# Sliding-window attention: turning the inverse softmax sums with a VectorE block transpose, a second output buffer, and reordered VectorE and TensorE steps

A Trainium2 kernel in raw Bass, reviewed for correctness before it was run.

## The reference

~~~python
import math
import jax, jax.numpy as jnp
from jax import lax
import numpy as np
D_MODEL = 1024
BATCH = 1
SEQ = 512
DEPTH = 2
HEAD_DIM = 64
N_HEADS = D_MODEL // HEAD_DIM
N_KV_HEADS = 4
GRID_W = 64
NA_ROWS_MAX = 8
NA_COLS = 16
WINDOW = 128
BLOCK = 128
N_BUCKETS = 32
MAX_EXACT = 8
MAX_DISTANCE = 128
D_FF = 4 * D_MODEL
N_MIXERS = 2
N_A_LAYERS = (DEPTH + 1) // 2
N_B_LAYERS = DEPTH // 2
EPS = 1e-6
kernel_name = "hybrid_natten_swa_sqrelu_encoder"
def rms_norm(x, g):
    xf = x.astype(jnp.float32)
    y = xf * lax.rsqrt(jnp.mean(xf * xf, axis=-1, keepdims=True) + EPS)
    return (y * g.astype(jnp.float32)).astype(x.dtype)
def t5_bucket(rel):
    half = N_BUCKETS // 2
    rel = jnp.asarray(rel, dtype=jnp.int32)
    base = jnp.where(rel > 0, half, 0)
    n = jnp.abs(rel)
    nf = jnp.maximum(n, 1).astype(jnp.float32)
    large = MAX_EXACT + (jnp.log(nf / MAX_EXACT) / math.log(MAX_DISTANCE / MAX_EXACT)
                         * (half - MAX_EXACT)).astype(jnp.int32)
    large = jnp.minimum(large, half - 1)
    return base + jnp.where(n < MAX_EXACT, n, large)
def neighbourhood_attention(h, w_qkv, rpb, w_o):
    B, S, D = h.shape
    rows = S // GRID_W
    kr = min(NA_ROWS_MAX, rows)
    qkv = jnp.einsum('bsd,de->bse', h, w_qkv).reshape(B, rows, GRID_W, 3, N_HEADS, HEAD_DIM)
    q = qkv[..., 0, :, :] * (HEAD_DIM ** -0.5)
    k = qkv[..., 1, :, :]
    v = qkv[..., 2, :, :]
    cols = np.arange(GRID_W)
    col_start = np.clip(cols - NA_COLS // 2, 0, GRID_W - NA_COLS)
    col_idx = col_start[:, None] + np.arange(NA_COLS)[None, :]
    dc = col_idx - cols[:, None] + (NA_COLS - 1)
    rpb_c = rpb[:, :, dc]
    def row_block(args):
        r, q_r = args
        rs = jnp.clip(r - kr // 2, 0, rows - kr)
        k_rows = lax.dynamic_slice_in_dim(k, rs, kr, axis=1)
        v_rows = lax.dynamic_slice_in_dim(v, rs, kr, axis=1)
        k_win = k_rows[:, :, col_idx]
        v_win = v_rows[:, :, col_idx]
        s = jnp.einsum('bchd,brckhd->bhcrk', q_r, k_win).astype(jnp.float32)
        dr = rs + jnp.arange(kr) - r + (NA_ROWS_MAX - 1)
        bias = jnp.transpose(rpb_c[:, dr], (0, 2, 1, 3))
        s = s + bias[None].astype(jnp.float32)
        p = jax.nn.softmax(s.reshape(B, N_HEADS, GRID_W, kr * NA_COLS), axis=-1)
        p = p.reshape(B, N_HEADS, GRID_W, kr, NA_COLS).astype(v.dtype)
        return jnp.einsum('bhcrk,brckhd->bchd', p, v_win)
    q_rows = jnp.moveaxis(q, 1, 0)
    o = lax.map(row_block, (jnp.arange(rows), q_rows))
    o = jnp.moveaxis(o, 0, 1).reshape(B, S, D)
    return jnp.einsum('bsd,de->bse', o, w_o)
def sliding_window_gqa(h, w_qkv, sinks, rel_table, w_o):
    B, S, D = h.shape
    nb = S // BLOCK
    G = N_HEADS // N_KV_HEADS
    kvd = N_KV_HEADS * HEAD_DIM
    qkv = jnp.einsum('bsd,de->bse', h, w_qkv)
    q = qkv[..., :D].reshape(B, nb, BLOCK, N_KV_HEADS, G, HEAD_DIM) * (HEAD_DIM ** -0.5)
    k = qkv[..., D:D + kvd].reshape(B, S, N_KV_HEADS, HEAD_DIM)
    v = qkv[..., D + kvd:].reshape(B, S, N_KV_HEADS, HEAD_DIM)
    def band(t):
        tp = jnp.pad(t, ((0, 0), (BLOCK, BLOCK), (0, 0), (0, 0)))
        tp = tp.reshape(B, nb + 2, BLOCK, N_KV_HEADS, HEAD_DIM)
        return jnp.concatenate([tp[:, :-2], tp[:, 1:-1], tp[:, 2:]], axis=2)
    kb, vb = band(k), band(v)
    s = jnp.einsum('bnqhgd,bnjhd->bhgnqj', q, kb).astype(jnp.float32)
    rel = (np.arange(3 * BLOCK) - BLOCK)[None, :] - np.arange(BLOCK)[:, None]
    key_pos = np.arange(nb)[:, None] * BLOCK + np.arange(3 * BLOCK)[None, :] - BLOCK
    mask = (np.abs(rel) <= WINDOW)[None] & ((key_pos >= 0) & (key_pos < S))[:, None, :]
    bias = jnp.transpose(rel_table[t5_bucket(rel)], (2, 0, 1)).astype(jnp.float32)
    bias = bias.reshape(N_KV_HEADS, G, 1, BLOCK, 3 * BLOCK)
    s = jnp.where(jnp.asarray(mask), s + bias, jnp.finfo(jnp.float32).min)
    sink = sinks.astype(jnp.float32).reshape(1, N_KV_HEADS, G, 1, 1, 1)
    m = jnp.maximum(jnp.max(s, axis=-1, keepdims=True), sink)
    p = jnp.exp(s - m)
    p = p / (jnp.sum(p, axis=-1, keepdims=True) + jnp.exp(sink - m))
    o = jnp.einsum('bhgnqj,bnjhd->bnqhgd', p.astype(v.dtype), vb).reshape(B, S, D)
    return jnp.einsum('bsd,de->bse', o, w_o)
def squared_relu_mlp(h, w_in, w_out):
    u = jnp.square(jax.nn.relu(jnp.einsum('bsd,df->bsf', h, w_in)))
    return jnp.einsum('bsf,fd->bsd', u, w_out)
def setup_inputs(seed: int = 0) -> dict:
    key = jax.random.key(seed)
    ks = jax.random.split(key, 14)
    f32 = jnp.float32
    D = D_MODEL
    kvd = N_KV_HEADS * HEAD_DIM
    res_scale = (2 * DEPTH) ** -0.5
    return {
        "x": jax.random.normal(ks[0], (BATCH, SEQ, D), f32),
        "mix_norm": 1.0 + 0.01 * jax.random.normal(ks[1], (DEPTH, D), f32),
        "mlp_norm": 1.0 + 0.01 * jax.random.normal(ks[2], (DEPTH, D), f32),
        "final_norm": 1.0 + 0.01 * jax.random.normal(ks[3], (D,), f32),
        "na_w_qkv": jax.random.normal(ks[4], (N_A_LAYERS, D, 3 * D), f32) * D ** -0.5,
        "na_rpb": 0.1 * jax.random.normal(ks[5], (N_A_LAYERS, N_HEADS, 2 * NA_ROWS_MAX - 1, 2 * NA_COLS - 1), f32),
        "na_w_o": jax.random.normal(ks[6], (N_A_LAYERS, D, D), f32) * D ** -0.5 * res_scale,
        "swa_w_qkv": jax.random.normal(ks[7], (N_B_LAYERS, D, D + 2 * kvd), f32) * D ** -0.5,
        "swa_sinks": 0.5 * jax.random.normal(ks[8], (N_B_LAYERS, N_HEADS), f32),
        "swa_w_o": jax.random.normal(ks[9], (N_B_LAYERS, D, D), f32) * D ** -0.5 * res_scale,
        "t5_rel_table": 0.1 * jax.random.normal(ks[10], (N_BUCKETS, N_HEADS), f32),
        "mlp_w_in": jax.random.normal(ks[11], (DEPTH, D, D_FF), f32) * D ** -0.5,
        "mlp_w_out": jax.random.normal(ks[12], (DEPTH, D_FF, D), f32) * D_FF ** -0.5 * res_scale,
    }
def reference(x, mix_norm, mlp_norm, final_norm, na_w_qkv, na_rpb, na_w_o,
              swa_w_qkv, swa_sinks, swa_w_o, t5_rel_table, mlp_w_in, mlp_w_out):
    for i in range(DEPTH):
        j = i // N_MIXERS
        h = rms_norm(x, mix_norm[i])
        if i % N_MIXERS == 0:
            x = x + neighbourhood_attention(h, na_w_qkv[j], na_rpb[j], na_w_o[j])
        else:
            x = x + sliding_window_gqa(h, swa_w_qkv[j], swa_sinks[j], t5_rel_table, swa_w_o[j])
        h = rms_norm(x, mlp_norm[i])
        x = x + squared_relu_mlp(h, mlp_w_in[i], mlp_w_out[i])
    return rms_norm(x, final_norm)
_drawn_inputs = setup_inputs
def setup_inputs(seed=0):
    import zlib
    import numpy as np
    out = dict(_drawn_inputs(seed))
    spreads = {}
    factors = {'mix_norm': 8.0,
     'mlp_norm': 6.749,
     'final_norm': 36.432,
     'na_rpb': 7.66,
     'swa_sinks': 8.0,
     't5_rel_table': 33.43}
    for name, (base, spread) in spreads.items():
        noise = np.random.default_rng([zlib.crc32(name.encode()), seed]).standard_normal(out[name].shape)
        drawn = base * np.exp(spread * noise) if base else spread * noise
        out[name] = __import__('jax').numpy.asarray(drawn.astype(out[name].dtype))
    for name, factor in factors.items():
        out[name] = (out[name] * factor).astype(out[name].dtype)
    return out
~~~

## The kernel before

This version passed the check below.

Parts that the change does not touch are left out, as marked.

~~~python
import numpy as np
from contextlib import ExitStack
import concourse.bass as bass
from concourse import mybir
F32 = mybir.dt.float32
F32R = mybir.dt.float32r
ALU = mybir.AluOpType
ACT = mybir.ActivationFunctionType
P = 128
D, SEQ, FF = 1024, 512, 4096
HD, HEADS, KV = 64, 16, 4
ROWS, COLS = 8, 64
NA_COLS = 16
KT = D // P
PAIRS = HEADS // 2
QT = SEQ // P
BLOCKS = 8
CHUNK = BLOCKS * P
HALF = FF // 2 // P
EPS = 1e-6
LOWEST = -3.0e38
QC = COLS // QT
WC = 32
WIN0 = [min(max(QC * j - NA_COLS // 2, 0), COLS - WC) for j in range(QT)]
U0 = [WIN0[j] - QC * j + NA_COLS for j in range(QT)]
BIASC = 48
RPB_R, RPB_C = 2 * ROWS - 1, 2 * NA_COLS - 1
PITCH = 64
BIAS_RUN = (ROWS - 1) * PITCH + BIASC
SW_FIRST = [0, 4, 1, 2, 3, 5]
SW_BLOCKS = [(0, 2), (0, 3), (1, 3), (2, 2)]
BAND = 3 * P
RELS = 2 * P + 1
T5_W = P - QC + BAND
UNIT = 6 * P
CH_NA, CH_NAO, CH_MLP0 = 0, 24, 32
CH_SW, CH_SWO, CH_MLP1 = 96, 108, 116
CHUNKS = 180
GR_NA, GR_NAO, GR_MLP0, GR_SW, GR_SWO, GR_MLP1 = 0, 24, 32, 80, 92, 100
EARLY = 4
EARLY_BLOCKS = ([(g, k) for g in (0, 1) for k in range(4)]
# ... lines 42 to 44 left out
LAST_OUT = 24
NA_EARLY = [(0, 8), (8, 14), (14, 20)]
SPLIT_AFTER = {0: 5, 2: 6, 4: 7, 6: 8, 7: 9}
UNITS_NA = 2 * PAIRS
TI_NA, TI_MLP0, TI_SW, TI_MLP1 = 0, 16, 48, 58
NORMS = 5
# ... lines 51 to 56 left out
        return At(self.a * n, self.b * n, self.i)
    @property
    def v(self):
        return self.a if self.i is None or self.b == 0 else self.i * self.b + self.a
    @property
    def half(self):
        return At(self.a // 2, self.b // 2, self.i)
    @property
    def odd(self):
        return self.a % 2
def encoder(nc, xT, wstream, gains, rpb, sinks, rel_table, na_mask, onehot, out):
    t5_dram = nc.dram_tensor("t5_shifted", (QC, HEADS, T5_W), F32, kind="Internal").ap()
    rden_dram = nc.dram_tensor("inverse_sums", (2, QT, P), F32, kind="Internal").ap()
    rpb_dram = nc.dram_tensor("rpb_reversed", (HEADS, RPB_R * PITCH), F32, kind="Internal").ap()
    with ExitStack() as ctx:
        def sb(name, shape, dt=F32):
            return ctx.enter_context(nc.sbuf_tensor(name, shape, dt))
        def sem(name):
            return ctx.enter_context(nc.semaphore(name))
        x = sb("x_res", [P, KT, SEQ])
        h_hi, h_lo = sb("h_hi", [P, KT, SEQ], F32R), sb("h_lo", [P, KT, SEQ], F32R)
        w_raw = sb("w_raw", [P, 2, CHUNK])
        w_hi, w_lo = sb("w_hi", [P, 2, CHUNK], F32R), sb("w_lo", [P, 2, CHUNK], F32R)
        u_hi, u_lo = sb("u_hi", [P, HALF, SEQ], F32R), sb("u_lo", [P, HALF, SEQ], F32R)
        k_hi, k_lo = sb("k_hi", [P, 2, SEQ], F32R), sb("k_lo", [P, 2, SEQ], F32R)
        v_parts = sb("v_parts", [P, 8, 2, 2, HD], F32R)
        v_quarters = v_parts[:].rearrange("p n h t d -> p n (h t) d")
        v_hi, v_lo = v_quarters[:, :, 0:4:3, :], v_quarters[:, :, 1:3, :]
        o_raw, o_tok = sb("o_raw", [P, 2, 2, HD]), sb("o_tok", [P, 2, 2, HD])
        pt_parts = sb("pt_parts", [P, 2, 8, P], F32R)
        pt_hi, pt_lo = pt_parts[:, 0, :, :], pt_parts[:, 1, :, :]
        bias = sb("bias_pairs", [P, 2, 2, ROWS * PITCH])
        probs = sb("probs", [P, 2 * UNIT])
        vT = sb("vT", [P, SEQ])
        bias_m = sb("bias_masked", [P, 2, QT, WC, ROWS])
        rpb_pad, rpb_in = sb("rpb_pad", [HEADS, RPB_R, PITCH]), sb("rpb_in", [HEADS, RPB_R, RPB_C])
        onehot_sb = sb("onehot_sb", [32, RELS])
        sqsum = sb("sqsum", [P, SEQ])
        rstd = sb("rstd", [P, SEQ])
        scaled = sb("scaled", [P, 2, SEQ])
        idle_a, idle_b = sb("idle_a", [P, P], F32R), sb("idle_b", [P, SEQ], F32R)
        first_std = sb("first_std", [P, QT])
        ident, ones = sb("ident", [P, P]), sb("ones", [P, P])
        mask = sb("mask", [P, QT, WC])
        gain = sb("gain", [P, NORMS * KT])
        eps, one = sb("eps", [P, 1]), sb("one", [P, 1])
        sink, nsink = sb("sink", [P, HEADS]), sb("nsink", [P, HEADS])
        table = sb("table", [32, HEADS])
        nmax, rsum = sb("nmax", [P, 2, QT]), sb("rsum", [P, 2, QT])
        esink, rden = sb("esink", [P, 2, QT]), sb("rden", [P, 2, 2, 2, 1])
        t5_row = vT[0:HEADS, :]
        last_std = sb("last_std", [P, 2, 2])
        sw_sink, sw_nsink = sb("sw_sink", [P, 2, 2]), sb("sw_nsink", [P, 2, 2])
        acc = [ctx.enter_context(nc.psum_tensor(f"acc{n}", [P, SEQ], F32)) for n in range(2)]
        s_ps = ctx.enter_context(nc.psum_tensor("s_ps", [P, 2, 512], F32))
        pt_ps = ctx.enter_context(nc.psum_tensor("pt_ps", [P, 8, P], F32))
        om_ps = ctx.enter_context(nc.psum_tensor("om_ps", [P, 2, QT, P], F32))
        o_ps, misc_ps = om_ps[:, 0, :, :], om_ps[:, 1, :, :]
        w_landed = [sem("w_landed0"), sem("w_landed1")]
        x_landed = [sem(f"x_landed{k}") for k in range(KT)]
        gain_landed, consts_landed, table_landed = sem("gain_landed"), sem("consts_landed"), sem("table_landed")
        rpb_landed, rpb_stored, t5_stored = sem("rpb_landed"), sem("rpb_stored"), sem("t5_stored")
        na_bias_landed = [sem("na_bias_landed0"), sem("na_bias_landed1")]
# ... lines 120 to 125 left out
        acc_taken = sem("acc_taken")
        early_done = sem("early_done")
        squared, tile_hi, tile_split = sem("squared"), sem("tile_hi"), sem("tile_split")
        x_prepared, h_split, sq_cleared = sem("x_prepared"), sem("h_split"), sem("sq_cleared")
        keys_doubled = sem("keys_doubled")
        idle_made, h_low, first_hi = sem("idle_made"), sem("h_low"), sem("first_hi")
        first_rstd_done, first_rstd_made = sem("first_rstd_done"), sem("first_rstd_made")
        stat_done, std_made, rstd_made = sem("stat_done"), sem("std_made"), sem("rstd_made")
        bias_made, logits_begun = sem("bias_made"), sem("logits_begun")
        scores_done, logits_made, probs_made = sem("scores_done"), sem("logits_made"), sem("probs_made")
        pt_done, pt_hi_made, pt_split, pv_done = sem("pt_done"), sem("pt_hi_made"), sem("pt_split"), sem("pv_done")
        o_added, o_summed, esink_made = sem("o_added"), sem("o_summed"), sem("esink_made")
        rden_stored, rden_landed = sem("rden_stored"), sem("rden_landed")
        vt_done, v_hi_made, v_split = sem("vt_done"), sem("v_hi_made"), sem("v_split")
        den_made, exp_made, na_first_logits = sem("den_made"), sem("exp_made"), sem("na_first_logits")
        o_shifted = sem("o_shifted")
        first_logits, first_queries_hi = sem("first_logits"), sem("first_queries_hi")
        o_hi_made, o_split = sem("o_hi_made"), sem("o_split")
        y_made = sem("y_made")
        last_rstd_done = sem("last_rstd_done")
        half_tokens = [slice(0, SEQ // 2), slice(SEQ // 2, SEQ)]
        last_stats = [[misc_ps[:, 0, 0:1], o_ps[:, 0, 0:1]], [pt_ps[:, 0, 0:1], s_ps[:, 0, 0:1]]]
        last_rstd = [misc_ps[:, 2:4, :], pt_ps[:, 2:4, :]]
        spare_hi, spare_lo = (t[:, 0:2, :].rearrange("p a b -> p (a b)") for t in (u_hi, u_lo))
        first_values = pt_ps[:, 4:8, :].rearrange("p a b -> p (a b)")
        LAST_G = GR_MLP1 + 24 + HALF + KT - 1
        def f32(ap):
            return ap.bitcast(F32)
        def tokens(t):
            return t.rearrange("p (r c) -> p r c", c=COLS)
        def by_column(t):
            return t.rearrange("p (c r) -> p r c", r=ROWS)
        def in_tiles(t):
            return t.rearrange("p (j r c) -> p j r c", j=QT, c=QC)
        def by_tile(t):
            return t.rearrange("p (r j c) -> p j r c", j=QT, c=QC)
# ... lines 162 to 173 left out
        TOP, BOTTOM = slice(0, HD), slice(HD, P)
        na_probs = probs[:, 0:QT * ROWS * WC].rearrange("p (j n) -> p j n", j=QT)
        HEAD_ROWS = (TOP, BOTTOM)
        def q_stack(odd, hh):
            return (u_lo if hh else u_hi)[:, 8 + odd, :]
        def k_stack_hi(kv, hh):
            return (k_lo if hh else k_hi)[:, kv, :]
        def k_stack_lo(kv, hh):
            return u_hi[:, 10 + 2 * kv + hh, :]
        def sw_probs(n, hh):
            blocks = SW_BLOCKS[n][1]
            at = (n % 2) * UNIT + blocks * P * hh
            return probs[:, at:at + blocks * P]
        def first_square(k):
            return probs[:, SEQ * (k % 3):SEQ * (k % 3 + 1)]
        def half_tiles(t, g):
            return by_tile(t)[:, 2 * g:2 * g + 2, :, :]
        def half_blocks(t, hh):
            return t[:, 256 * hh:256 * (hh + 1)]
        sw_v = v_parts[:].rearrange("p n h t d -> p n (h t d)").rearrange("p n (t h d) -> p n t h d", t=2, h=2)
        sw_v_hi, sw_v_lo = sw_v[:, :, 0, :, :], sw_v[:, :, 1, :, :]
        sw_pt = u_lo[:, 10:16, :].rearrange("p a b -> p (a b)").rearrange("p (t b h u q) -> p t b h u q", t=2, b=3, h=2, u=2)
        sw_rden = vT[:].rearrange("p (g n) -> p g n", g=2)
        sw_o = o_tok[:].rearrange("p h j d -> p (h j d)")
        def dens_of(t, g):
            return t[:, g, :, :, :].rearrange("p a b c -> p (a b c)")
        def sw_pt_part(t, n):
            first, blocks = SW_BLOCKS[n]
            first -= n // 2
            return sw_pt[:, t, first:first + blocks, :, n % 2, :].rearrange("p b h q -> p (b h) q")
        def sw_unit_by(p, n, by):
            return p + (n + by) // 4, (n + by) % 4
        def sw_bank(g):
            return misc_ps if g else o_ps
        def sw_unit(p, n):
            return p * 4 + (UNITS_NA + n)
        block = ctx.enter_context(nc.Block())
        @block.sync
        def _(sp):
            def load_weights(c, place=None):
                if c.a >= 2 or c.b:
                    sp.wait_ge(w_split, (c + -1).v)
                sp.dma_start(w_raw[:, c.odd, :], wstream[c.v if place is None else place]).then_inc(w_landed[c.odd], 16)
            def turn_inverse(p, g):
                sp.wait_ge(den_made, (p * 4 + (HEADS + 2 * g + 2)).v)
                if p.a >= 1:
                    sp.wait_ge(o_summed, (p * 2 + (HEADS - 1 + g)).v)
                sp.dma_start(rden_dram[g].rearrange("t q -> q t"), dens_of(rden, g), allow_slow_non_contiguous=True).then_inc(rden_stored, 16)
                sp.wait_ge(rden_stored, (p * 32 + 16 * (g + 1)).v)
                for hh in range(2):
                    sp.dma_start(sw_rden[HEAD_ROWS[hh], g, :], rden_dram[g, 2 * hh:2 * hh + 2, :].rearrange("t q -> (t q)").partition_broadcast(HD)
                                 ).then_inc(rden_landed, 16)
            def sw_step(m, before=True):
                if before:
                    turn_inverse(m + -2, 1)
                load_weights(m + (CH_SW + 7))
                turn_inverse(m + -1, 0)
            load_weights(At(0))
            for k in range(2):
                sp.dma_start(x[:, k, :], xT[k]).then_inc(x_landed[k], 16)
            sp.dma_start(rpb_in[:], rpb).then_inc(rpb_landed, 16)
            load_weights(At(1))
            for k in range(2, KT):
                sp.dma_start(x[:, k, :], xT[k]).then_inc(x_landed[k], 16)
            load_weights(At(2))
            load_weights(At(3))
            with sp.Fori(2, CH_SW // 2) as i:
                for n in range(2):
                    load_weights(At(n, 2, i))
# ... lines 243 to 252 left out
            for k in range(KT):
                sp.wait_ge(y_made, k + 1)
                sp.dma_start(out[k][:, half_tokens[0]], x[:, k, half_tokens[0]]).then_inc(y_stored, 16)
            for k in range(0, KT, 2):
                sp.wait_ge(y_made, KT + k + 2)
                sp.dma_start(out[k:k + 2, :, half_tokens[1]].rearrange("k p t -> p k t"),
                             x[:, k:k + 2, half_tokens[1]]).then_inc(y_stored, 16)
            sp.wait_ge(y_stored, 16 * (KT + KT // 2))
        @block.gpsimd
        def _(pool):
# ... lines 263 to 325 left out
            for q in range(QC):
                pool.dma_start(t5_dram[q], t5_row[:, QC - 1 - q:QC - 1 - q + T5_W]).then_inc(t5_stored, 16)
            pool.wait_ge(bias_made, HEADS)
            pool.wait_ge(t5_stored, 16 * QC)
            pool.wait_ge(nsink_made, 1)
# ... lines 331 to 349 left out
        def _(pe):
# ... lines 351 to 356 left out
            def u_tile(k):
                return u_hi[:, k, :], u_lo[:, k, :]
            def part(c, g, tile, ks, k0=0, first=True, last=True, taken=False, bank=None, weights=None):
                hi, lo = weights or (w_hi[:, c.odd, :], w_lo[:, c.odd, :])
                bank = acc[g.odd][:] if bank is None else bank
# ... lines 362 to 371 left out
            ALL = range(BLOCKS)
            def early_part(ch, gr, heads_before, start, stop):
                heads = 0
                for n in range(start, stop):
# ... lines 376 to 382 left out
                    if 2 * (k + 1) > heads:
                        heads = 2 * (k + 1)
                        pe.wait_ge(o_split, heads_before + heads)
                    bank = acc[g][:] if g < 2 else s_ps[:, g - 2, :]
                    odd = (ch + c) % 2
# ... lines 388 to 392 left out
            def statistics(n):
                pe.wait_ge(h_split, KT * (n + 1))
                nc.tensor.matmul(flat(misc_ps[:]), ones[:], sqsum[:], start=True, stop=True).then_inc(stat_done, 1)
            def keep_busy(count):
                for _ in range(count):
# ... lines 398 to 429 left out
            def head_products(dst, queries, keys):
# ... lines 431 to 436 left out
                return ins
            def na_scores(p, g):
                unit = p * 2 + g
                if unit.a >= 1:
# ... lines 441 to 480 left out
            def na_step(m, dense=True):
                p, c, g = m + -1, m * 3 + CH_NA, m * 3 + GR_NA
                def dense_part(n, first=0, last=KT):
                    if dense:
                        part(c + n, g + n, h_tile, ALL[first:last])
                    else:
                        start, stop = NA_EARLY[n]
                        early_part(CH_NAO, GR_NAO, 0, start + first, min(start + last, stop))
                pe.wait_ge(tile_split, (p * 2 + (TI_NA + 2)).v)
                na_scores(p, 0)
                dense_part(0, 0, KT - 2)
                na_v_blocks(p, 0)
                dense_part(0, KT - 2, KT)
                na_transpose(p, 0)
                na_v_blocks(p, 1)
                na_scores(p, 1)
                dense_part(1)
                na_values(p, 0)
                na_transpose(p, 1)
                dense_part(2)
                na_values(p, 1)
            def output_projection(ch, gr, heads_before, start, with_table):
                early_part(ch, gr, heads_before, start, LAST_OUT)
                if with_table:
                    pe.wait_ge(table_landed, 16 * 2)
                    outputs_read(At(UNITS_NA))
                    nc.tensor.matmul(flat(misc_ps[:])[0:HEADS, 0:RELS], table[:], onehot_sb[:], start=True,
                                     stop=True).then_inc(t5_product, 1)
                early_part(ch, gr, heads_before, LAST_OUT, len(EARLY_BLOCKS))
                for n in range(2):
                    pe.wait_ge(acc_taken, gr + n + 1)
                    part(At(ch + EARLY + n), At(gr + EARLY + n), u_tile, ALL, taken=True)
                for n in range(2, 4):
                    part(At(ch + EARLY + n), At(gr + EARLY + n), u_tile, ALL)
# ... lines 515 to 598 left out
            def sw_values(p, g):
                pe.wait_ge(pt_split, (sw_unit(p, 2 * g + 1) + 1).v)
                pe.wait_ge(o_summed, (p * 2 + (HEADS - 1 + g)).v)
                dst = flat(sw_bank(g)).rearrange("p (h u q) -> p h u q", h=2, u=2)
                def products(b, units, start=False, stop=False):
# ... lines 604 to 611 left out
                products(only, slice(1 - g, 2 - g))
                products(both[1], slice(0, 2), stop=True).then_inc(pv_done, 2)
            def sw_v_blocks(kv):
                pe.wait_ge(acc_taken, GR_SW + 2 * kv + 3)
                if kv:
                    pe.wait_ge(v_split, UNITS_NA + 1)
                transpose_v([vT[:, b * P:(b + 1) * P] for b in range(QT)])
            def sw_step(m, before=True, last=None):
                p, c, g = m + -1, m + (CH_SW + 4), m + (GR_SW + 4)
                def dense_part(n):
# ... lines 622 to 677 left out
        def _(act):
            def split_weights(c):
                if c.a >= 2:
                    act.wait_ge(w_used, (c + -1).v)
                act.wait_ge(w_landed[c.odd], ((c.half + 1) * 16).v)
                nc.scalar.copy(w_hi[:, c.odd, :], w_raw[:, c.odd, :]).then_inc(w_hi_made, 1)
            def prepare_x(n, k, landed):
                tile = k + KT * n
# ... lines 686 to 702 left out
            def first_deviation():
# ... lines 704 to 706 left out
                act.wait_ge(first_rstd_done, 1)
                nc.scalar.copy(rstd[:], flat(misc_ps[:])).then_inc(first_rstd_made, 1)
            def first_tiles():
                act.wait_ge(w_landed[0], 16 * 2)
                nc.scalar.copy(spare_hi, w_raw[:, 0, :]).then_inc(w_hi_made, 1)
                first_deviation()
                split_weights(At(3))
# ... lines 714 to 716 left out
            def tile_high(g, e, dst, square=None, order=None):
# ... lines 718 to 722 left out
                if order is not None:
                    dst, src = order[0](dst), order[1](src)
                nc.scalar.copy(dst, src).then_inc(tile_hi, 1)
            def queries_high(m):
                first = m.a == 0 and m.b == 0
                act.wait_ge(acc_taken, GR_SW + 2 if first else (m + (GR_SW + 5)).v)
                src = scaled[:, 1 if first else m.odd, :]
                nc.scalar.copy(q_stack(m.odd, 0)[TOP, :], src[TOP, :]).then_inc(first_queries_hi, 1)
                nc.scalar.copy(q_stack(m.odd, 1)[BOTTOM, :], src[BOTTOM, :]).then_inc(tile_hi, 1)
            def keys_high(kv):
                act.wait_ge(acc_taken, GR_SW + 3 * kv + 1)
# ... lines 734 to 738 left out
            def v_high(batch, dst):
                act.wait_ge(vt_done, (batch + 1).v)
                nc.scalar.copy(dst, misc_ps[:].rearrange("p n (h d) -> p n h d", h=2)).then_inc(v_hi_made, 1)
            def exponent(src, slot, i):
                return nc.scalar.activation(src, src, ACT.Exp, bias=nmax[:, slot, i:i + 1], scale=-1.0,
                                            accum_out=rsum[:, slot, i:i + 1])
            def pt_high(unit, blocks):
                act.wait_ge(pt_done, (unit + 1).v)
                nc.scalar.copy(pt_hi[:, 0:blocks, :], pt_ps[:, 0:blocks, :]).then_inc(pt_hi_made, 1)
            def na_o_shift(p, g):
                unit = p * 2 + g
# ... lines 750 to 752 left out
                nc.scalar.copy(o_far[TOP, :, :], om_ps[BOTTOM, :, 0, :])
                nc.scalar.copy(o_far[BOTTOM, :, :], om_ps[TOP, :, 2, :]).then_inc(o_shifted, 1)
            def na_o_high(p, g):
                unit = p * 2 + g
                act.wait_ge(o_summed, (unit + 1).v)
                nc.scalar.copy(half_tiles(u_hi[:, p.v, :], g),
                               o_t.rearrange("p j (r c) -> p j r c", c=QC)).then_inc(o_hi_made, 1)
            def na_exp(p, g):
                unit = p * 2 + g
# ... lines 762 to 767 left out
            def na_normalise(p, g):
                unit = p * 2 + g
                act.wait_ge(den_made, (unit + 1).v)
                for i in range(4):
                    ins = nc.scalar.activation(na_probs[:, i, :], na_probs[:, i, :], ACT.Copy,
                                               scale=rden[:, g, i // 2, i % 2, :])
                ins.then_inc(probs_made, 1)
            def na_step(m, dense=True, before=True):
                p, c, g = m + -1, m * 3 + CH_NA, m * 3 + GR_NA
                if before:
# ... lines 778 to 862 left out
            def sw_sinks(p, g):
                if g == 0:
                    act.wait_ge(sinks_placed, (p + 1).v)
                for hh in range(2):
                    s = slice(2 * hh, 2 * hh + 2)
                    ins = nc.scalar.activation(esink[:, g, s], nmax[:, g, s], ACT.Exp, bias=sw_sink[:, p.odd, hh:hh + 1])
                ins.then_inc(esink_made, 1)
            def sw_pt_high(p, n):
                act.wait_ge(pt_done, (sw_unit(p, n) + 1).v)
                nc.scalar.copy(sw_pt_part(0, n), pt_ps[:, 0:2 * SW_BLOCKS[n][1], :]).then_inc(pt_hi_made, 1)
            def sw_o_high(p, g):
                act.wait_ge(o_summed, (p * 2 + (HEADS + g + 1)).v)
                nc.scalar.copy(half_blocks(u_hi[:, p.v, :], g), sw_o).then_inc(o_hi_made, 1)
            def sw_step(m, before=True, dense=True):
                p = m + -1
                for n in range(4):
                    if before or n >= 1:
                        sw_pt_high(*sw_unit_by(p, n, -1))
                    if n == 0 and before:
                        sw_o_high(p + -1, 0)
                    if n == 2 and dense:
                        queries_high(m)
                    sw_exp(p, n, 0)
                    sw_exp(p, n, 1)
                    if n == 1:
                        sw_sinks(p, 0)
                    if n == 2 and before:
                        sw_o_high(p + -1, 1)
                    if n == 3:
# ... lines 892 to 939 left out
        def _(dve):
# ... lines 941 to 946 left out
            def finish_x(n, k):
                tile = k + KT * n
                dve.wait_ge(x_prepared, (tile + 1).v)
                if n < NORMS - 1:
                    nc.vector.scalar_tensor_tensor(out=h_lo[:, k.v, :], in0=x[:, k.v, :],
                                                   scalar=gain[:, bass.ds(tile.v, 1)], in1=f32(h_hi[:, k.v, :]),
                                                   op0=ALU.mult, op1=ALU.subtract).then_inc(h_low, 1)
                dve.wait_ge(sq_cleared, n + 1)
                if tile.a >= 1:
# ... lines 956 to 958 left out
            def reciprocal_deviation(n):
                dve.wait_ge(std_made, n + 1)
                nc.vector.reciprocal(rstd[:], rstd[:]).then_inc(rstd_made, 1)
                dve.wait_ge(rstd_made, n + 1)
            def scale(c, g, dst, factor, op=ALU.mult, order=lambda t: t, bank=None):
                bank = acc[g.odd][:] if bank is None else bank
                dve.wait_ge(w_used, (c + 1).v)
                nc.vector.scalar_tensor_tensor(out=dst, in0=order(bank), scalar=factor,
                                               in1=order(rstd[:]), op0=op, op1=ALU.mult).then_inc(acc_taken, 1)
            def scale_tile(c, g, e, factor, op=ALU.mult):
                if e.a >= 2:
                    dve.wait_ge(tile_split, (e + -1).v)
# ... lines 971 to 983 left out
            def na_inverse(p, g):
                unit = p * 2 + g
                dve.wait_ge(exp_made, (unit + 1).v)
                nc.vector.reciprocal(dens_of(rden, g), rsum[:, g, :]).then_inc(den_made, 1)
            def na_o_sum(p, g):
                unit = p * 2 + g
                dve.wait_ge(pv_done, (unit + 1).v)
                dve.wait_ge(o_shifted, (unit + 1).v)
                if unit.a >= 1:
                    dve.wait_ge(o_split, unit.v)
                nc.vector.tensor_tensor(o_t[TOP, :, :], om_ps[TOP, :, 0, :], o_far[TOP, :, :], ALU.add)
                nc.vector.tensor_tensor(o_t[BOTTOM, :, :], om_ps[BOTTOM, :, 3, :], o_far[BOTTOM, :, :],
# ... lines 996 to 1000 left out
            def na_o_low(p, g):
                unit = p * 2 + g
                dve.wait_ge(o_hi_made, (unit + 1).v)
                nc.vector.tensor_tensor(half_tiles(u_lo[:, p.v, :], g), o_t.rearrange("p j (r c) -> p j r c", c=QC),
                                        half_tiles(f32(u_hi[:, p.v, :]), g), ALU.subtract).then_inc(o_split, 1)
            def logits(dst, scores, add, start, slot, i):
                return nc.vector.tensor_tensor_reduce(out=dst, in0=scores, in1=add, scale=-1.0, scalar=start,
# ... lines 1008 to 1021 left out
            def first_low(k):
                dve.wait_ge(first_hi, k + 1)
                nc.vector.scalar_tensor_tensor(out=h_lo[:, k, :], in0=x[:, k, :], scalar=gain[:, k:k + 1],
                                               in1=f32(h_hi[:, k, :]), op0=ALU.mult, op1=ALU.subtract).then_inc(h_low, 1)
            def first_sum(k):
                dve.wait_ge(x_prepared, k + 1)
# ... lines 1028 to 1032 left out
            def first_tiles():
                dve.wait_ge(w_hi_made, 3)
                nc.vector.tensor_tensor(spare_lo, w_raw[:, 0, :], f32(spare_hi), ALU.subtract).then_inc(w_split, 1)
                dve.wait_ge(std_made, 1)
                nc.vector.reciprocal(first_std[:], first_std[:]).then_inc(rstd_made, 1)
                dve.wait_ge(first_rstd_made, 1)
                scale_tile(At(0), At(0), At(TI_NA), HD ** -0.5)
# ... lines 1040 to 1043 left out
                scale(At(2), At(2), by_column(vT[:, :]), 1.0, order=tokens, bank=first_values)
            def na_step(m, dense=True, before=True):
                p, c, g = m + -1, m * 3 + CH_NA, m * 3 + GR_NA
                na_logits(p, 0)
# ... lines 1048 to 1080 left out
            def add_early(ch, done_before, k):
# ... lines 1082 to 1085 left out
                bank = acc[k][:] if k < 2 else s_ps[:, k - 2, :]
                nc.vector.tensor_tensor(x[:, k, :], bank, x[:, k, :], ALU.add).then_inc(acc_taken, 1)
            def output_projection(ch, gr, norm):
                def add(k):
# ... lines 1090 to 1103 left out
            def last_norm():
                def add(n):
                    t = half_tokens[n]
                    dve.wait_ge(w_used, CHUNKS - 1 + n)
                    nc.vector.tensor_tensor(x[:, KT - 1, t], acc[1 - n][:, t], x[:, KT - 1, t],
                                            ALU.add).then_inc(acc_taken, 1)
                def reciprocal(n):
                    dve.wait_ge(std_made, NORMS + n)
                    nc.vector.reciprocal(last_std[:, n, :], last_std[:, n, :]).then_inc(rstd_made, 1)
                    dve.wait_ge(last_rstd_done, n + 1)
                def result(n, k):
                    t = half_tokens[n]
                    nc.vector.scalar_tensor_tensor(out=x[:, k, t], in0=x[:, k, t],
                                                   scalar=gain[:, 4 * KT + k:4 * KT + k + 1], in1=flat(last_rstd[n]),
                                                   op0=ALU.mult, op1=ALU.mult).then_inc(y_made, 1)
                add(0)
                reciprocal(0)
# ... lines 1121 to 1128 left out
            def mlp(ch, gr, ti, norm):
                for half in range(2):
                    c0, g0 = ch + 32 * half, gr + 24 * half
                    if half == 0:
                        reciprocal_deviation(norm)
                    def hidden(f, split=True):
                        e = f + (ti + HALF * half)
                        scale_tile(f + c0, f + g0, e, 0.0, ALU.max)
# ... lines 1137 to 1177 left out
                at = (kb - n + 1) * P
                for hh in range(2):
                    ins = logits(sw_probs(n, hh), s_ps[:, hh, 0:nb * P], bias[:, p.odd, hh, at:at + nb * P], sw_nsink[:, p.odd, hh:hh + 1],
                                 n // 2, 2 * hh + n % 2)
                    if hh == 0:
                        ins.then_inc(first_logits, 1)
                ins.then_inc(logits_made, 1)
            def sw_inverse(p, g):
                made = p * 4 + (HEADS + 2 * g)
                dve.wait_ge(esink_made, (p * 2 + (g + 1)).v)
                nc.vector.tensor_tensor(dens_of(rden, g), rsum[:, g, :], esink[:, g, :], ALU.add).then_inc(den_made, 1)
                dve.wait_ge(den_made, (made + 1).v)
                nc.vector.reciprocal(dens_of(rden, g), dens_of(rden, g)).then_inc(den_made, 1)
            def sw_pt_low(p, n):
                dve.wait_ge(pt_hi_made, (sw_unit(p, n) + 1).v)
                nc.vector.tensor_tensor(sw_pt_part(1, n), pt_ps[:, 0:2 * SW_BLOCKS[n][1], :], f32(sw_pt_part(0, n)),
                                        ALU.subtract).then_inc(pt_split, 1)
            def sw_normalise(p, g):
                dve.wait_ge(pv_done, (sw_unit(p, 2 * g + 1) + 1).v)
                dve.wait_ge(rden_landed, (p * 64 + 32 * (g + 1)).v)
                dve.wait_ge(o_split, (p * 2 + (HEADS + g)).v)
                bank = flat(sw_bank(g)).rearrange("p (h n) -> p h n", h=2)
                for hh in range(2):
                    rows = HEAD_ROWS[hh]
                    ins = nc.vector.tensor_tensor(sw_o[rows, :], bank[rows, hh, :], sw_rden[rows, g, :], ALU.mult)
                ins.then_inc(o_summed, 1)
            def sw_o_low(p, g):
                dve.wait_ge(o_hi_made, (p * 2 + (HEADS + g + 1)).v)
                nc.vector.tensor_tensor(half_blocks(u_lo[:, p.v, :], g), sw_o, half_blocks(f32(u_hi[:, p.v, :]), g),
                                        ALU.subtract).then_inc(o_split, 1)
            def scale_first_queries():
                scale_tile(At(CH_SW + 1), At(GR_SW + 1), At(TI_SW + 1), HD ** -0.5)
            def scale_queries(m):
                scale_tile(m + (CH_SW + 4), m + (GR_SW + 4), m + (TI_SW + 2), HD ** -0.5)
            def queries_low(m):
                first = m.a == 0 and m.b == 0
                src = scaled[:, 1 if first else m.odd, :]
                for hh in range(2):
                    if hh == 0:
                        dve.wait_ge(first_queries_hi, (m + 1).v)
                    else:
# ... lines 1219 to 1225 left out
                for hh in range(2):
                    own = HEAD_ROWS[hh]
                    ins = nc.vector.tensor_tensor(k_stack_lo(kv, hh)[own, :], scaled[own, 0, :],
                                                  f32(k_stack_hi(kv, hh)[own, :]), ALU.subtract)
                ins.then_inc(tile_split, 1)
            def sw_step(m, before=True, dense=True):
                p = m + -1
                for n in range(4):
                    if n == 0 and before:
                        sw_normalise(p + -1, 0)
                    if before or n >= 1:
                        sw_pt_low(*sw_unit_by(p, n, -1))
                    if n < 3 or dense:
                        sw_logits(*sw_unit_by(p, n, 1))
                    if n == 0 and before:
                        sw_inverse(p + -1, 1)
                    if n == 0:
                        split_weights(m + (CH_SW + 5))
                    if n == 0 and before:
                        sw_o_low(p + -1, 0)
                    if n == 1 and dense:
                        scale_queries(m)
                    if n == 1:
                        sw_inverse(p, 0)
                    if n == 2 and before:
                        sw_normalise(p + -1, 1)
                    if n == 2 and dense:
                        queries_low(m)
                    if n == 2 and before:
                        sw_o_low(p + -1, 1)
                    if n == 3 and not dense:
                        split_weights(m + (CH_SW + 6))
            nc.vector.memset(ones[:], 1.0).then_inc(filled, 1)
            nc.vector.memset(eps[:], EPS).then_inc(filled, 1)
            dve.wait_ge(filled, 1)
            nc.vector.tensor_copy(idle_a[:], ones[:]).then_inc(idle_made, 1)
            nc.vector.tensor_copy(idle_b[:].rearrange("p (a b) -> p a b", a=QT),
                                  ones[:, None, :].to_broadcast([P, QT, P])).then_inc(idle_made, 1)
            clear_squares(0)
            split_weights(At(0))
            dve.wait_ge(gain_landed, 16)
            first_low(0)
            first_low(1)
            split_weights(At(1))
            first_low(2)
# ... lines 1271 to 1276 left out
            first_tiles()
            na_step(At(1), before=False)
            with dve.Fori(0, 3) as i:
                for n in range(2):
# ... lines 1281 to 1284 left out
            dve.wait_ge(consts_landed, 16 * 2)
            nc.vector.tensor_scalar(nsink[:], sink[:], -1.0, None, ALU.mult).then_inc(nsink_made, 1)
            nc.vector.memset(t5_row, LOWEST).then_inc(t5_cleared, 1)
            dve.wait_ge(t5_cleared, 1)
            dve.wait_ge(t5_product, 1)
            nc.vector.tensor_copy(t5_row[:, P - 1:P - 1 + RELS], flat(misc_ps[:])[0:HEADS, 0:RELS]).then_inc(t5_made, 1)
            clear_squares(1)
            output_projection(CH_NAO, GR_NAO, 1)
# ... lines 1293 to 1356 left out
def kernel(x, mix_norm, mlp_norm, final_norm, na_w_qkv, na_rpb, na_w_o, swa_w_qkv, swa_sinks, swa_w_o,
# ... lines 1358 to 1391 left out
    args = [nc.dram_tensor(k, a.shape, mybir.dt.from_np(a.dtype), kind="ExternalInput").ap()
            for k, a in arrays.items()]
    out = nc.dram_tensor("out_y", (KT, P, SEQ), F32, kind="ExternalOutput").ap()
# ... lines 1395 to 1398 left out
~~~

## The change

The inverse softmax sums of the sliding-window layer used to reach DRAM through an element-by-element transposing DMA. Now VectorE writes the reciprocals into a 32-wide block, transposes 32×32 blocks, and SP stores four contiguous pieces before the broadcast load. The normalised output gets one buffer per half (`o_tok`, `o_raw`), so the second half need not wait for the first to be split. `sw_inverse` of the previous pair moves ahead of the logits, and in the neighbourhood layer `na_scores(p, 1)` is issued before `na_v_blocks(p, 1)`, so that dependent work starts sooner.

~~~diff
--- before.py
+++ after.py
@@ -8,8 +8,9 @@
 ACT = mybir.ActivationFunctionType
 P = 128
 D, SEQ, FF = 1024, 512, 4096
 HD, HEADS, KV = 64, 16, 4
+TURN = 32
 ROWS, COLS = 8, 64
 NA_COLS = 16
 KT = D // P
 PAIRS = HEADS // 2
@@ -65,9 +66,9 @@
     def odd(self):
         return self.a % 2
 def encoder(nc, xT, wstream, gains, rpb, sinks, rel_table, na_mask, onehot, out):
     t5_dram = nc.dram_tensor("t5_shifted", (QC, HEADS, T5_W), F32, kind="Internal").ap()
-    rden_dram = nc.dram_tensor("inverse_sums", (2, QT, P), F32, kind="Internal").ap()
+    rden_dram = nc.dram_tensor("inverse_sums", (2, TURN, P), F32, kind="Internal").ap()
     rpb_dram = nc.dram_tensor("rpb_reversed", (HEADS, RPB_R * PITCH), F32, kind="Internal").ap()
     with ExitStack() as ctx:
         def sb(name, shape, dt=F32):
             return ctx.enter_context(nc.sbuf_tensor(name, shape, dt))
@@ -103,8 +104,9 @@
         sink, nsink = sb("sink", [P, HEADS]), sb("nsink", [P, HEADS])
         table = sb("table", [32, HEADS])
         nmax, rsum = sb("nmax", [P, 2, QT]), sb("rsum", [P, 2, QT])
         esink, rden = sb("esink", [P, 2, QT]), sb("rden", [P, 2, 2, 2, 1])
+        sw_inv, sw_turned = sb("sw_inv", [P, 2, TURN]), sb("sw_turned", [P, 2, TURN])
         t5_row = vT[0:HEADS, :]
         last_std = sb("last_std", [P, 2, 2])
         sw_sink, sw_nsink = sb("sw_sink", [P, 2, 2]), sb("sw_nsink", [P, 2, 2])
         acc = [ctx.enter_context(nc.psum_tensor(f"acc{n}", [P, SEQ], F32)) for n in range(2)]
@@ -134,8 +136,9 @@
         bias_made, logits_begun = sem("bias_made"), sem("logits_begun")
         scores_done, logits_made, probs_made = sem("scores_done"), sem("logits_made"), sem("probs_made")
         pt_done, pt_hi_made, pt_split, pv_done = sem("pt_done"), sem("pt_hi_made"), sem("pt_split"), sem("pv_done")
         o_added, o_summed, esink_made = sem("o_added"), sem("o_summed"), sem("esink_made")
+        inv_cleared, inv_turned = sem("inv_cleared"), sem("inv_turned")
         rden_stored, rden_landed = sem("rden_stored"), sem("rden_landed")
         vt_done, v_hi_made, v_split = sem("vt_done"), sem("v_hi_made"), sem("v_split")
         den_made, exp_made, na_first_logits = sem("den_made"), sem("exp_made"), sem("na_first_logits")
         o_shifted = sem("o_shifted")
@@ -193,9 +196,9 @@
         sw_v = v_parts[:].rearrange("p n h t d -> p n (h t d)").rearrange("p n (t h d) -> p n t h d", t=2, h=2)
         sw_v_hi, sw_v_lo = sw_v[:, :, 0, :, :], sw_v[:, :, 1, :, :]
         sw_pt = u_lo[:, 10:16, :].rearrange("p a b -> p (a b)").rearrange("p (t b h u q) -> p t b h u q", t=2, b=3, h=2, u=2)
         sw_rden = vT[:].rearrange("p (g n) -> p g n", g=2)
-        sw_o = o_tok[:].rearrange("p h j d -> p (h j d)")
+        sw_o = [t[:].rearrange("p h j d -> p (h j d)") for t in (o_tok, o_raw)]
         def dens_of(t, g):
             return t[:, g, :, :, :].rearrange("p a b c -> p (a b c)")
         def sw_pt_part(t, n):
             first, blocks = SW_BLOCKS[n]
@@ -214,13 +217,14 @@
                 if c.a >= 2 or c.b:
                     sp.wait_ge(w_split, (c + -1).v)
                 sp.dma_start(w_raw[:, c.odd, :], wstream[c.v if place is None else place]).then_inc(w_landed[c.odd], 16)
             def turn_inverse(p, g):
-                sp.wait_ge(den_made, (p * 4 + (HEADS + 2 * g + 2)).v)
+                sp.wait_ge(inv_turned, (p * 2 + (g + 1)).v)
                 if p.a >= 1:
                     sp.wait_ge(o_summed, (p * 2 + (HEADS - 1 + g)).v)
-                sp.dma_start(rden_dram[g].rearrange("t q -> q t"), dens_of(rden, g), allow_slow_non_contiguous=True).then_inc(rden_stored, 16)
-                sp.wait_ge(rden_stored, (p * 32 + 16 * (g + 1)).v)
+                for q in range(P // TURN):
+                    sp.dma_start(rden_dram[g, 0:QT, TURN * q:TURN * (q + 1)], sw_turned[TURN * q:TURN * q + QT, g, :]).then_inc(rden_stored, 16)
+                sp.wait_ge(rden_stored, ((p * 2 + (g + 1)) * (16 * (P // TURN))).v)
                 for hh in range(2):
                     sp.dma_start(sw_rden[HEAD_ROWS[hh], g, :], rden_dram[g, 2 * hh:2 * hh + 2, :].rearrange("t q -> (t q)").partition_broadcast(HD)
                                  ).then_inc(rden_landed, 16)
             def sw_step(m, before=True):
@@ -491,10 +495,10 @@
                 dense_part(0, 0, KT - 2)
                 na_v_blocks(p, 0)
                 dense_part(0, KT - 2, KT)
                 na_transpose(p, 0)
+                na_scores(p, 1)
                 na_v_blocks(p, 1)
-                na_scores(p, 1)
                 dense_part(1)
                 na_values(p, 0)
                 na_transpose(p, 1)
                 dense_part(2)
@@ -871,9 +875,9 @@
                 act.wait_ge(pt_done, (sw_unit(p, n) + 1).v)
                 nc.scalar.copy(sw_pt_part(0, n), pt_ps[:, 0:2 * SW_BLOCKS[n][1], :]).then_inc(pt_hi_made, 1)
             def sw_o_high(p, g):
                 act.wait_ge(o_summed, (p * 2 + (HEADS + g + 1)).v)
-                nc.scalar.copy(half_blocks(u_hi[:, p.v, :], g), sw_o).then_inc(o_hi_made, 1)
+                nc.scalar.copy(half_blocks(u_hi[:, p.v, :], g), sw_o[g]).then_inc(o_hi_made, 1)
             def sw_step(m, before=True, dense=True):
                 p = m + -1
                 for n in range(4):
                     if before or n >= 1:
@@ -1186,25 +1190,34 @@
                 made = p * 4 + (HEADS + 2 * g)
                 dve.wait_ge(esink_made, (p * 2 + (g + 1)).v)
                 nc.vector.tensor_tensor(dens_of(rden, g), rsum[:, g, :], esink[:, g, :], ALU.add).then_inc(den_made, 1)
                 dve.wait_ge(den_made, (made + 1).v)
-                nc.vector.reciprocal(dens_of(rden, g), dens_of(rden, g)).then_inc(den_made, 1)
+                if p.a == 0:
+                    dve.wait_ge(inv_cleared, 1)
+                else:
+                    dve.wait_ge(inv_turned, (p * 2 + (g - 1)).v)
+                nc.vector.reciprocal(sw_inv[:, g, 0:QT], dens_of(rden, g)).then_inc(den_made, 1)
+                dve.wait_ge(den_made, (made + 2).v)
+                if p.a >= 1:
+                    dve.wait_ge(rden_stored, ((p * 2 + (g - 1)) * (16 * (P // TURN))).v)
+                nc.vector.transpose(sw_turned[:, g, :], sw_inv[:, g, :]).then_inc(inv_turned, 1)
             def sw_pt_low(p, n):
                 dve.wait_ge(pt_hi_made, (sw_unit(p, n) + 1).v)
                 nc.vector.tensor_tensor(sw_pt_part(1, n), pt_ps[:, 0:2 * SW_BLOCKS[n][1], :], f32(sw_pt_part(0, n)),
                                         ALU.subtract).then_inc(pt_split, 1)
             def sw_normalise(p, g):
                 dve.wait_ge(pv_done, (sw_unit(p, 2 * g + 1) + 1).v)
                 dve.wait_ge(rden_landed, (p * 64 + 32 * (g + 1)).v)
-                dve.wait_ge(o_split, (p * 2 + (HEADS + g)).v)
+                if p.a >= 1:
+                    dve.wait_ge(o_split, (p * 2 + (HEADS - 1 + g)).v)
                 bank = flat(sw_bank(g)).rearrange("p (h n) -> p h n", h=2)
                 for hh in range(2):
                     rows = HEAD_ROWS[hh]
-                    ins = nc.vector.tensor_tensor(sw_o[rows, :], bank[rows, hh, :], sw_rden[rows, g, :], ALU.mult)
+                    ins = nc.vector.tensor_tensor(sw_o[g][rows, :], bank[rows, hh, :], sw_rden[rows, g, :], ALU.mult)
                 ins.then_inc(o_summed, 1)
             def sw_o_low(p, g):
                 dve.wait_ge(o_hi_made, (p * 2 + (HEADS + g + 1)).v)
-                nc.vector.tensor_tensor(half_blocks(u_lo[:, p.v, :], g), sw_o, half_blocks(f32(u_hi[:, p.v, :]), g),
+                nc.vector.tensor_tensor(half_blocks(u_lo[:, p.v, :], g), sw_o[g], half_blocks(f32(u_hi[:, p.v, :]), g),
                                         ALU.subtract).then_inc(o_split, 1)
             def scale_first_queries():
                 scale_tile(At(CH_SW + 1), At(GR_SW + 1), At(TI_SW + 1), HD ** -0.5)
             def scale_queries(m):
@@ -1234,12 +1247,12 @@
                     if n == 0 and before:
                         sw_normalise(p + -1, 0)
                     if before or n >= 1:
                         sw_pt_low(*sw_unit_by(p, n, -1))
+                    if n == 0 and before:
+                        sw_inverse(p + -1, 1)
                     if n < 3 or dense:
                         sw_logits(*sw_unit_by(p, n, 1))
-                    if n == 0 and before:
-                        sw_inverse(p + -1, 1)
                     if n == 0:
                         split_weights(m + (CH_SW + 5))
                     if n == 0 and before:
                         sw_o_low(p + -1, 0)
@@ -1254,8 +1267,9 @@
                     if n == 2 and before:
                         sw_o_low(p + -1, 1)
                     if n == 3 and not dense:
                         split_weights(m + (CH_SW + 6))
+            nc.vector.memset(sw_inv[:], 1.0).then_inc(inv_cleared, 1)
             nc.vector.memset(ones[:], 1.0).then_inc(filled, 1)
             nc.vector.memset(eps[:], EPS).then_inc(filled, 1)
             dve.wait_ge(filled, 1)
             nc.vector.tensor_copy(idle_a[:], ones[:]).then_inc(idle_made, 1)
~~~

## The check

The check is the build for the chip, then a run in the instruction-level simulator with its race detector on. The run must end, and the outputs must be finite and agree with the reference within bounds. The ways it can end:

A. it passes
B. a data race: two accesses to the same memory (SBUF, PSUM or DRAM) that nothing orders, a PSUM bank conflict among them
C. a semaphore race: a wait that different increments can meet, or an increment or clear that is not ordered with a wait and can change what the wait sees
D. deadlock or hang: instructions wait on each other for ever, whether the build finds the cycle, the simulator stops, or the run times out
E. NaN or inf turns up in an output or on the way
F. wrong values: finite, but they differ from the reference by more than the check allows
G. a read of memory that was never written or still holds another tile's data, or an access out of bounds
H. the build refuses the kernel: no space, an operand or instruction that the hardware rules do not allow, or a check of the builder such as low-precision accumulation
I. the chip stops the program with an error

## The review, before the run

**Layout of the turn.** The Trainium skill's VectorE page says the engine's transpose works on independent 32×32 blocks. So `sw_turned[32q+t, g, i]` holds `sw_inv[32q+i, g, t]`. The store of `sw_turned[32q:32q+4, g, :]` to `rden_dram[g, 0:4, 32q:32q+32]` therefore puts query 32q+i of slot t in its place. Slot order is still 2·hh + u, and the broadcast load still reads rows `2*hh:2*hh+2`. Rows 4 to 31 of `rden_dram` are neither written nor read.

**Uninitialised reads.** The transpose reads 32 columns and the reciprocal writes four. `memset(sw_inv[:], 1.0)` covers the rest, and the `p.a == 0` branch waits on `inv_cleared` before first use.

**Counts.**
- `den_made`: 16 from the first layer, then two per inverse. `made` is 16+4p+2g, so the waits at `made + 1` and `made + 2` match.
- `inv_turned`: one per inverse in the order (0,0), (0,1), (1,0). SP waits for 2p+g+1. VectorE waits for 2p+g−1, which is (p−1, g).
- `rden_stored`: four DMAs of 16 make 64 per turn. SP waits for 64(2p+g+1) before issuing the loads, so turns cannot mix. The VectorE wait for 64(2p+g−1) is (p−1, g). The last value is 1024.

**Loop guards.** These deserve the least trust. `p.a >= 1` tests only the constant part of the index. If the hidden loop passes `At(n + 2, 2, i)`, then `p + -1` has `a == 0` for n = 0. The guarded waits then vanish on later trips as well, for pairs 2 and 4. Each hazard has another order:
- `sw_turned[:, 1, :]` against the previous store: SP waits on `rden_stored` before the load. VectorE waits on that load's `rden_landed` in `sw_normalise(p-1, 1)`, before the next inverse.
- `sw_inv` against the previous transpose: the same chain starts at `inv_turned`.
- `sw_o[g]` against its old readers: ScalarE's read is closed by `o_hi_made` in `sw_o_low`. VectorE's own read is closed by the `den_made` self-waits of an inverse lying between the two.
- `rden_dram[1]` and `sw_rden`: `sw_normalise(p-1, 1)` finishes before `sw_inverse(p, 1)`, through `o_summed` and `o_hi_made`.

For p = 0 the removed `o_split` wait is covered, because PE waits on `o_split` for all heads in the output projection and VectorE waits on PE afterwards.

**Two output buffers.** `o_raw` and `o_tok` are both [P, 256] when flattened. The visible NA code indicates that `o_raw` serves the shifted halves there, which `na_o_sum` has finished reading by this layer. The wait 2p+15+g is exactly `sw_o_low(p-1, g)`.

**Moved inverse.** `sw_inverse(p-1, 1)` needs `esink_made` from the end of ScalarE's previous step. `sw_pt_low` just before it already waits for a later ScalarE instruction, so no cycle arises. It stays behind `sw_normalise(p-1, 0)`, so the order of turns is unchanged. `rsum[:, 1]` is rewritten only after logits that follow on VectorE.

**PE reorder.** `na_scores(p, 1)` writes `s_ps`. `na_transpose(p, 0)` must come after the probabilities of that unit, hence after VectorE read the old scores. Nothing visible makes the scores depend on `na_v_blocks(p, 1)`, which uses `misc_ps`. Both still precede `dense_part(1)`, including the early projection that may use `s_ps`.

**Build.** SBUF tensors total about 210,100 bytes per partition before the change. The new pair adds 512, against about 208 KiB usable (224 KiB less the 16 KiB descriptor scratch). The DMA pieces have 128-byte contiguous rows. Two semaphores are added. The transpose operands are [128, 32] fp32; acceptance by the builder is the remaining build risk.

**Numerics.** The reciprocals are the same values; only their transport changes.

Chances: A 79%, B 6%, C 3%, D 4%, E 1%, F 2%, G 1%, H 4%, I 0%.

Forecast: A

## The result

The version failed with a semaphore race.

~~~text
SemaphoreRace: SP (I-135) increments semaphore 165:rden_landed from 64 to 80 and is not ordered after DVE (I-5979)'s wait for it >= 64, which can be met by SP (I-124) (incremented it to 48), SP (I-125) (incremented it to 64) and also by SP (I-125) (incremented it to 64) and this update: on hardware the wait may pass after either.
~~~

## The repair

A later version passed the same check. Against the failing version:

~~~diff
--- before.py
+++ after.py
@@ -132,19 +132,19 @@
         keys_doubled = sem("keys_doubled")
         idle_made, h_low, first_hi = sem("idle_made"), sem("h_low"), sem("first_hi")
         first_rstd_done, first_rstd_made = sem("first_rstd_done"), sem("first_rstd_made")
         stat_done, std_made, rstd_made = sem("stat_done"), sem("std_made"), sem("rstd_made")
         bias_made, logits_begun = sem("bias_made"), sem("logits_begun")
         scores_done, logits_made, probs_made = sem("scores_done"), sem("logits_made"), sem("probs_made")
         pt_done, pt_hi_made, pt_split, pv_done = sem("pt_done"), sem("pt_hi_made"), sem("pt_split"), sem("pv_done")
         o_added, o_summed, esink_made = sem("o_added"), sem("o_summed"), sem("esink_made")
         inv_cleared, inv_turned = sem("inv_cleared"), sem("inv_turned")
-        rden_stored, rden_landed = sem("rden_stored"), sem("rden_landed")
+        rden_stored, rden_landed = ([sem(f"{n}{g}") for g in range(2)] for n in ("rden_stored", "rden_landed"))
         vt_done, v_hi_made, v_split = sem("vt_done"), sem("v_hi_made"), sem("v_split")
         den_made, exp_made, na_first_logits = sem("den_made"), sem("exp_made"), sem("na_first_logits")
         o_shifted = sem("o_shifted")
         first_logits, first_queries_hi = sem("first_logits"), sem("first_queries_hi")
         o_hi_made, o_split = sem("o_hi_made"), sem("o_split")
         y_made = sem("y_made")
         last_rstd_done = sem("last_rstd_done")
         half_tokens = [slice(0, SEQ // 2), slice(SEQ // 2, SEQ)]
         last_stats = [[misc_ps[:, 0, 0:1], o_ps[:, 0, 0:1]], [pt_ps[:, 0, 0:1], s_ps[:, 0, 0:1]]]
@@ -216,23 +216,23 @@
             def load_weights(c, place=None):
                 if c.a >= 2 or c.b:
                     sp.wait_ge(w_split, (c + -1).v)
                 sp.dma_start(w_raw[:, c.odd, :], wstream[c.v if place is None else place]).then_inc(w_landed[c.odd], 16)
             def turn_inverse(p, g):
                 sp.wait_ge(inv_turned, (p * 2 + (g + 1)).v)
                 if p.a >= 1:
                     sp.wait_ge(o_summed, (p * 2 + (HEADS - 1 + g)).v)
                 for q in range(P // TURN):
-                    sp.dma_start(rden_dram[g, 0:QT, TURN * q:TURN * (q + 1)], sw_turned[TURN * q:TURN * q + QT, g, :]).then_inc(rden_stored, 16)
-                sp.wait_ge(rden_stored, ((p * 2 + (g + 1)) * (16 * (P // TURN))).v)
+                    sp.dma_start(rden_dram[g, 0:QT, TURN * q:TURN * (q + 1)], sw_turned[TURN * q:TURN * q + QT, g, :]).then_inc(rden_stored[g], 16)
+                sp.wait_ge(rden_stored[g], ((p + 1) * (16 * (P // TURN))).v)
                 for hh in range(2):
                     sp.dma_start(sw_rden[HEAD_ROWS[hh], g, :], rden_dram[g, 2 * hh:2 * hh + 2, :].rearrange("t q -> (t q)").partition_broadcast(HD)
-                                 ).then_inc(rden_landed, 16)
+                                 ).then_inc(rden_landed[g], 16)
             def sw_step(m, before=True):
                 if before:
                     turn_inverse(m + -2, 1)
                 load_weights(m + (CH_SW + 7))
                 turn_inverse(m + -1, 0)
             load_weights(At(0))
             for k in range(2):
                 sp.dma_start(x[:, k, :], xT[k]).then_inc(x_landed[k], 16)
             sp.dma_start(rpb_in[:], rpb).then_inc(rpb_landed, 16)
@@ -1192,27 +1192,27 @@
                 nc.vector.tensor_tensor(dens_of(rden, g), rsum[:, g, :], esink[:, g, :], ALU.add).then_inc(den_made, 1)
                 dve.wait_ge(den_made, (made + 1).v)
                 if p.a == 0:
                     dve.wait_ge(inv_cleared, 1)
                 else:
                     dve.wait_ge(inv_turned, (p * 2 + (g - 1)).v)
                 nc.vector.reciprocal(sw_inv[:, g, 0:QT], dens_of(rden, g)).then_inc(den_made, 1)
                 dve.wait_ge(den_made, (made + 2).v)
                 if p.a >= 1:
-                    dve.wait_ge(rden_stored, ((p * 2 + (g - 1)) * (16 * (P // TURN))).v)
+                    dve.wait_ge(rden_stored[g], (p * (16 * (P // TURN))).v)
                 nc.vector.transpose(sw_turned[:, g, :], sw_inv[:, g, :]).then_inc(inv_turned, 1)
             def sw_pt_low(p, n):
                 dve.wait_ge(pt_hi_made, (sw_unit(p, n) + 1).v)
                 nc.vector.tensor_tensor(sw_pt_part(1, n), pt_ps[:, 0:2 * SW_BLOCKS[n][1], :], f32(sw_pt_part(0, n)),
                                         ALU.subtract).then_inc(pt_split, 1)
             def sw_normalise(p, g):
                 dve.wait_ge(pv_done, (sw_unit(p, 2 * g + 1) + 1).v)
-                dve.wait_ge(rden_landed, (p * 64 + 32 * (g + 1)).v)
+                dve.wait_ge(rden_landed[g], ((p + 1) * 32).v)
                 if p.a >= 1:
                     dve.wait_ge(o_split, (p * 2 + (HEADS - 1 + g)).v)
                 bank = flat(sw_bank(g)).rearrange("p (h n) -> p h n", h=2)
                 for hh in range(2):
                     rows = HEAD_ROWS[hh]
                     ins = nc.vector.tensor_tensor(sw_o[g][rows, :], bank[rows, hh, :], sw_rden[rows, g, :], ALU.mult)
                 ins.then_inc(o_summed, 1)
             def sw_o_low(p, g):
                 dve.wait_ge(o_hi_made, (p * 2 + (HEADS + g + 1)).v)
~~~

## Why

The fault is one semaphore, `rden_landed`, shared by two streams of turns that can be in flight together. `turn_inverse` ends with two loads into `sw_rden`, each `.then_inc(rden_landed, 16)`, and SP does not wait for them to land before it goes on to the next turn. VectorE takes the total as proof of a particular turn: `dve.wait_ge(rden_landed, (p * 64 + 32 * (g + 1)).v)`.

The turns are issued in the order (p,g) = (0,0), (0,1), (1,0). Their loads bring the count to 16 and 32, then 48 and 64, then 80 and 96. So the wait for 64 belongs to `sw_normalise` of (0,1), I-124 and I-125 are that turn's loads, and I-135 is the first load of (1,0).

The numbering agrees if each wait counts as one instruction. After I-125 come the `w_split` wait, the weight DMA, the `inv_turned` wait, the `o_summed` wait, four stores, the `rden_stored` wait and then the load. That is ten instructions, I-126 to I-135.

SP can issue I-135 before VectorE has passed its wait for 64. It needs these:
- `inv_turned` 3, from `sw_inverse(1, 0)`. VectorE runs this under `if n == 1:`, while the wait for 64 comes later in the same step, under `if n == 2 and before: sw_normalise(p + -1, 1)`.
- `o_summed` 1·2 + 15 + 0 = 17, which is `sw_normalise(0, 0)`, not (0,1).
- `w_split` 104 for that weight load, made by `split_weights(m + (CH_SW + 5))` at n = 0 of the same step, taking one `w_split` per chunk.
- its own stores, through `rden_stored`.

None of these follows the wait for 64, and none shows that I-124 has landed. As the message has it, the total 64 can therefore be 32 + I-124 + I-125, or 32 + I-125 + I-135. With increments of I-135 counted toward the total, VectorE can multiply by rows of `sw_rden[:, 1, :]` that have not arrived.

The repair cures this with one `rden_landed` per g and the wait `dve.wait_ge(rden_landed[g], ((p + 1) * 32).v)`. The next increment of `rden_landed[1]` comes from turn (p+1, 1). That turn needs `sw_inverse(p+1, 1)`, which VectorE runs in the step after `sw_normalise(p, 1)`. For g = 0, `sw_inverse(p+1, 0)` at n = 1 follows `sw_normalise(p, 0)` at n = 0 of the same step. So each wait can be met only by the loads it means.

Splitting `rden_stored`, with the two changed waits on it, is not needed for the reported race. SP already waited for each turn's full 64 before it went on, so stores of two turns could not mix. The split of `rden_landed` alone was not run.

The evidence does not settle why the version before passed. Its printed lines have the same shared `rden_landed`, the same load order, the same place for `sw_inverse(p, 0)` before `sw_normalise(p + -1, 1)`, and an `o_summed` wait of 17. The change replaced one slow element-wise store by four row stores and moved `sw_inverse(p + -1, 1)` earlier, so the timing around the loads differs. The shape of the store differs too. By the Trainium skill's page "DMA: Bandwidth & Descriptors", the old store's 128 rows spread it over 16 DMA engines, and each engine's increment lands only after that engine's earlier writes, so SP's wait on `rden_stored` would also have shown that the earlier loads had landed. A new store has 4 rows and so 4 engines, and its completion says nothing of the other 12. That fits the two outcomes, but no run printed here shows that the detector follows it.

## On a chip

It could do harm: the Trainium skill's page "DMA: Bandwidth & Descriptors" says completion is not FIFO per issuing engine and reports stale data on trn2 when two DMAs in flight shared one semaphore. Here VectorE would scale part of an output by old bytes in `sw_rden`, giving wrong values without an error. The window looks narrow, since on some engine part of I-124 or I-125 would have to be in flight after four later stores had completed, while other engines had already counted their share of I-135; no chip run is shown.

## The review in hindsight

The "Counts" list works through `den_made`, `inv_turned` and `rden_stored` but leaves out `rden_landed`, whose increments SP does not wait for before it issues the next turn's loads. For `rden_stored` it asked the right question and answered it: "so turns cannot mix".

The step that went wrong is "VectorE waits on that load's `rden_landed` in `sw_normalise(p-1, 1)`, before the next inverse." It assumed that reaching the total identifies that turn's loads. The order it drew for `sw_turned` still holds, since every load that can complete that total is issued after the `rden_stored` wait; what does not hold is that both loads of the turn have arrived. The next inverse of g = 1 does come later, but the next turn on the same semaphore is (p, 0), whose `sw_inverse` runs at n = 1, ahead of that wait at n = 2.

Two printed places show this: the end of `turn_inverse`, with no wait after the loads, and the n = 1 and n = 2 branches of VectorE's `sw_step`. The `o_summed` wait in `turn_inverse`, worked out for (1,0), gives 17 and not 18.

The place it trusted least, the `p.a >= 1` guards, was not what failed. C got 3%.

## What to carry to other kernels

For every semaphore that several DMAs increment, ask of each wait which sets of increments could add up to its value, and whether the next DMA on it is issued only after that wait has passed. A matching total in program order is not enough, because DMAs from one engine may complete out of order. When a change alters the speed, shape or place of transfers in a two-way interleaved stream, redo this check for the unchanged semaphores too, and give each slot in flight its own semaphore.
